# A change to a kernel

A Trainium2 kernel in raw Bass. Each change is traced through the code before it is run; then its result is given, and at the end why.

## The inputs

From the reference program:

~~~python
D_MODEL = 1024
BATCH = 1
SEQ = 256
DEPTH = 1
CHUNK = 64
HEAD_DIM = 64
N_HEADS_A = 8
N_HEADS_B = 8
D_A = N_HEADS_A * HEAD_DIM
D_B = N_HEADS_B * HEAD_DIM
D_MIX = D_A + D_B
N_LEFT_CHUNKS = 8
BAND_CHUNKS = N_LEFT_CHUNKS + 1
REL_CLIP = 128
Q_BLOCK = 128
D_FF = 2816
CONV_WIDTH = 3
LN_EPS = 1e-5
DEEPNORM_ALPHA = (2.0 * DEPTH) ** 0.25
DEEPNORM_BETA = (8.0 * DEPTH) ** -0.25
PROJ_COLS = 3 * D_A + N_HEADS_A + 3 * D_B
SPLITS = (D_A, 2 * D_A, 3 * D_A, 3 * D_A + N_HEADS_A,
          3 * D_A + N_HEADS_A + D_B, 3 * D_A + N_HEADS_A + 2 * D_B)
DEPTH_2 = 2
RET_HEADS = 4
RET_DK = 256
RET_DV = 512
RET_CHUNK = 128
MLA_HEADS = 8
MLA_NOPE = 128
MLA_ROPE = 64
MLA_V = 128
MLA_Q_RANK = 256
MLA_KV_RANK = 256
ATTN_Q_BLOCK = 128
MOBA_HEADS = 16
MOBA_DH = D_MODEL // MOBA_HEADS
MOBA_BLOCK = 256
MOBA_TOPK = 3
MOBA_Q_CHUNK = 32
ROPE_THETA = 10000.0
RMS_EPS = 1e-6
NEG = -1e30
DN_ALPHA = (2.0 * DEPTH_2) ** 0.25
DN_BETA = (8.0 * DEPTH_2) ** -0.25
N_ODD = DEPTH_2 // 2
def setup_inputs(seed=0):
    out = dict(first_inputs(seed))
    for name, value in second_inputs(seed + 1).items():
        if name != "x":
            out[name + "_2"] = value
    return out
def setup_inputs(seed=0):
    import zlib
    import numpy as np
    out = dict(_drawn_inputs(seed))
    spreads = {}
    factors = {'rel_bias': 3.554,
     'conv_b': 6.068,
     'ln2_b': 2.72,
     'q_norm_even_2': 8.0,
     'w_uq_even_2': 2.99,
     'kv_norm_even_2': 8.0}
    for name, (base, spread) in spreads.items():
        noise = np.random.default_rng([zlib.crc32(name.encode()), seed]).standard_normal(out[name].shape)
        drawn = base * np.exp(spread * noise) if base else spread * noise
        out[name] = __import__('jax').numpy.asarray(drawn.astype(out[name].dtype))
    for name, factor in factors.items():
        out[name] = (out[name] * factor).astype(out[name].dtype)
    return out
~~~

## The kernel

This version passes the check below. Parts that the changes do not touch are left out, as marked.

~~~python
from contextlib import ExitStack
import numpy as np
import concourse.bass as bass
from concourse import mybir
ALU = mybir.AluOpType
ACT = mybir.ActivationFunctionType
AX_X = mybir.AxisListType.X
F32 = mybir.dt.float32
F32R = mybir.dt.float32r
I32 = mybir.dt.int32
P = 128
S = 256
NT = S // P
D = 1024
# ... lines 15 to 28 left out
HD = 64
# ... lines 30 to 38 left out
QA, KA, VA, FA, QB, KB, VB = 0, 512, 1024, 1536, 1544, 2056, 2568
# ... lines 40 to 42 left out
def chunks():
    out = []
    def add(name, kind, n_units, src, tiles, who, evac, pick, **kw):
        out.append(dict(name=name, kind=kind, n=n_units, src=src, tiles=tiles, who=who, evac=evac, pick=pick, **kw))
# ... lines 47 to 49 left out
    def feat(name, c0, s, half):
        add(f"{name}{half}", "F", 2, "X", k8, "act", ("copy_feat", name[0], s, 2 * half, 2),
            ("w_in", None, cols(c0 + 256 * half, 256)))
    add("f", "F", 1, "X", k8, "dve", ("forget",), ("w_in", None, None))
    feat("kA", KA, 0, 0)
# ... lines 55 to 62 stand in the diff
        for name, c0 in (("k", KB), ("q", QB)):
            add(f"{name}B1{unit - 2}", "F", 1, "X", k8, "act", ("copy_feat", name, 1, unit, 1),
                ("w_in", None, cols(c0 + P * unit, P)))
    add("out1", "B", 8, "S", k8, "dve", ("norm", 0), ("w_out", k8, None))
# ... lines 67 to 74 left out
    def mla(half):
# ... lines 76 to 78 left out
        heads = range(4 * half, 4 * half + 4)
# ... lines 80 to 86 left out
        for name, c0 in (("k", RK), ("q", RQ)):
# ... lines 88 to 114 left out
    def moba_qk(half, a):
        for name, c0 in (("k", 1024), ("q", 0)):
            add(f"m{name}{half}{a}", "F", 2, "X", k8, "dve", ("rope", name, 1 - half, 2 * a, 64),
                ("w_in_odd", None, [c0 + 512 * half + 256 * a + 64 * h + i for h in range(4) for i in turn_perm]), after_ret=4)
    def moba_gate(half, a):
        add(f"mgt{half}{a}", "F", 2, "X", k8, "dve", ("gate", 1 - half, a),
            ("w_in_odd", None, cols(3072 + 512 * half + 256 * a, 256)), after_ret=4)
    moba_v(0)
# ... lines 123 to 133 stand in the diff
    at, held, n_act, n_dve, u = 0, [None] * 4, 0, 0, 0
    for c, ch in enumerate(out):
        w = width[ch["kind"]]
        if ch.get("in_job"):
            ch["bank"], ch["before"] = 4, {}
        else:
            at = ch.get("at", (at + w - 1) // w * w % 4)
# ... lines 141 to 144 left out
            at = (at + w) % 4
# ... lines 146 to 153 left out
CH = chunks()
BY = {ch["name"]: i for i, ch in enumerate(CH)}
PIECES = [(c, i) for c, ch in enumerate(CH) for i in range(ch["n"])]
NU = len(PIECES)
OVER = {}
# ... lines 159 to 172 left out
JOBS = []
for h in range(8):
    JOBS.append(dict(kind="fox", s=0, h=h, qk=["f", f"kA{h // 4}", f"qA{h // 4}"], v="vA", g=None, tile=h // 2))
for h in range(8):
    u = "0" if h < 4 else f"1{h // 2 - 2}"
    JOBS.append(dict(kind="band", s=1, h=h, qk=[f"kB{u}", f"qB{u}"], v="vB", g=None, tile=4 + h // 2))
for h in range(8):
    JOBS.append(dict(kind="mla", s=0, h=h % 4, qk=["kpe", f"mlaq{h // 4}", f"mlakv{h // 4}"], v=f"mlakv{h // 4}",
                     g=f"mg{h // 4}{h // 2 % 2}", tile=h))
# ... lines 182 to 187 stand in the diff
    return len(TJ) - 1
def plan():
    order, given, pending, turning = [], set(), [], []
# ... lines 191 to 194 left out
    def background():
        if pending and pending[0][0] <= given:
            _, steps, gives = pending.pop(0)
# ... lines 198 to 200 left out
    def require(names):
        while not names <= given:
# ... lines 203 to 205 left out
            need, steps, gives = pending.pop(0)
# ... lines 207 to 221 left out
    def run(name, rate, needs=lambda i: set(), early=0, between=(), tail=(), inside={}):
# ... lines 223 to 271 left out
    def attention(jobs):
        firsts = list(jobs)[::2]
        of = "L1" if firsts[0] < 16 else "L2" if firsts[0] < 24 else "L3"
        def done(p):
# ... lines 276 to 299 stand in the diff
            pending.append((set(), [("pt", p), ("pt", p + 1)], set()))
            pending.append(({JOBS[p]["v"]}, [("pv", p)], set()))
            pending.append((gates(p), [("yout", p)], set()))
            pending.append((set(), [("ylo", p)], done(p)))
            return
        for i, e in enumerate(firsts + [None]):
            p = firsts[i - 1] if i else None
            need, steps = [set() for _ in range(4)], [[] for _ in range(4)]
# ... lines 308 to 321 left out
            gives = set() if p is None else done(p)
# ... lines 323 to 330 left out
        pending.extend((set(), [], set()) for _ in range(3))
# ... lines 332 to 348 left out
    for i, st in enumerate((tok0[0], tok1[0], tok0[1], tok1[1])):
        emit(st)
        if i < 3:
# ... lines 352 to 363 stand in the diff
    run("up01", 0, early=4, between=rest)
    first = [("turn", new_t(("up", t), ("conv", t), False, t, t, 2)) for t in (0, 1)]
    first = [first[0], ("conv", 0), first[1], ("conv", 1), ("gelu", 0)]
# ... lines 367 to 381 left out
    rest = norm_second(1, CH[BY["rv0"]]["u0"] + 4)
# ... lines 383 to 413 left out
    run("out2", 1, lambda i: {f"L2y{i}"}, early=2, tail=turn_x(3, 0), inside={(4, 0): [("load", "ln", 2)]})
    rest = norm_second(2, CH[BY["mv0"]]["u0"] + 4)
    run("mv0", 0, early=4, between=rest)
# ... lines 417 to 423 stand in the diff
    for part_ in ("norm_mean", "norm_scale"):
        for q in range(2):
            emit((part_, 3, 1, q))
    emit(("store",))
    assert not pending, pending
    return order
ORDER = plan()
assert [s[1] for s in ORDER if s[0] == "evac"] == list(range(len(CH)))
# ... lines 432 to 438 stand in the diff
    if step[0] == "mm":
        return [2 * step[2], 2 * step[2] + 1] if step[1] == DOWN else []
    return BANKS[step[0]](step[-1]) if step[0] in BANKS else []
BANK_BEFORE = {}
_last = {}
for _s in ORDER:
    _banks = job_banks(_s)
    if _banks:
        BANK_BEFORE[_s] = sorted({_last[b] for b in _banks if b in _last})
        _last.update({b: _s for b in _banks})
FILLED = {}
_seen = {}
for _s in ORDER:
    if _s[0] == "turn":
        d = TJ[_s[1]]["dst"]
        if d[0] == "S":
            for _i in range(TJ[_s[1]]["tiles"]):
                _seen[("S", d[1] + _i)] = ("turn", _s[1])
        elif d[0] == "X":
            _seen[d] = ("turn", _s[1])
# ... lines 459 to 466 stand in the diff
RET_TURN = {r: max((n for n in RANK if TJ[n]["src"][:2] == ("ry", r)), key=RANK.get) for r in range(4)}
CONST = {}
_at = 0
# ... lines 470 to 494 left out
def build(nc, t):
    with ExitStack() as ctx:
# ... lines 497 to 503 left out
        X = sb("X", [P, KT, 2, S], F32R)
# ... lines 505 to 507 left out
        decay = sb("decay", [P, 4, S])
        ryb = sb("ryb", [P, NT, 512])
        cst = sb("cst", [P, NCONST])
        qT = [sb(f"qT{s}", [P, 4, S]) for s in (0, 1)]
        kT = [sb(f"kT{s}", [P, 4, S]) for s in (0, 1)]
        vv = [sb(f"v{s}", [P, NT, 512]) for s in (0, 1)]
# ... lines 514 to 518 left out
        ptb = sb("ptb", [P, 2, 3 * P])
        ph = sb("ph", [P, 2, 3 * P], F32R)
        small = sb("small", [P, 96])
        tab = sb("tab", [P, 2, 2, S])
        cvp = sb("cvp", [P, 4, 2, FT])
        forgot = [x[:, :, :].rearrange("p t (h s) -> p (t h) s", s=S) for x in (rot, ryb)]
        corner = tab[:, :, :, :].rearrange("p a b (h n) -> p (a b h) n", n=P)
        cum_dram = nc.dram_tensor("cum", (8, S), F32, kind="Internal").ap()
        acc = ctx.enter_context(nc.psum_tensor("acc", [P, 8, 512], F32))
# ... lines 528 to 533 stand in the diff
        bias = gate[:, :, :, :].rearrange("p s t n -> p (s t n)").rearrange("p (h k) -> p h k", h=8)
        conv = [vv[b][:, 0, :].rearrange("p (i s) -> p i s", i=2) for b in (0, 1)]
        gel = [vv[b][:, 1, 0:256] for b in (0, 1)]
        hh = [vv[b][:, 1, 256:512] for b in (0, 1)]
        gateT = gate[:, :, :, :].rearrange("p s t n -> p s (t n)").rearrange("p s (f q) -> p s f q", f=4)
# ... lines 539 to 543 left out
        sin_arg = kT[0][:, 0:2, :]
        cos_arg = kT[0][:, 2:4, :]
        posi = ptb[:, 0, 0:S].bitcast(I32)
# ... lines 547 to 555 stand in the diff
        rstd = small[:, 44:48]
        half_neg = small[:, 48:52]
        ssq = small[:, 56:60]
# ... lines 559 to 561 left out
        ident = const("ident")
        def home(u, parts):
            ring, over = ((w_hi, S_hi), (w_lo, S_lo))[parts == "lo"]
            if u in OVER:
                at = OVER[u][0]
# ... lines 567 to 571 left out
        t_ready, t_hi, t_lo = sem("t_ready"), sem("t_hi"), sem("t_lo")
        sc_ready, max_done, exp_done = sem("sc_ready"), sem("max_done"), sem("exp_done")
        pt_ready, pt_copied, o_ready, y_done = sem("pt_ready"), sem("pt_copied"), sem("o_ready"), sem("y_done")
        p_done, y_hi, y_lo = sem("p_done"), sem("y_hi"), sem("y_lo")
# ... lines 576 to 580 left out
        ln_g_in, ln_b_in, even_in, rg_in = sem("ln_g_in"), sem("ln_b_in"), sem("even_in"), sem("rg_in")
# ... lines 582 to 594 left out
        rope_done = sem("rope_done")
        rv_hi, rp_ready, rp_hi = sem("rv_hi"), sem("rp_ready"), sem("rp_hi")
# ... lines 597 to 601 left out
        ROPES = [c for c, ch in enumerate(CH) if ch["evac"][0] in ("rope", "mla_q")]
# ... lines 603 to 613 left out
        def chunk_waits(eng, c, banks):
            waits = {}
            for b in banks:
# ... lines 617 to 620 left out
                if bank_of(0, b - old["bank"]) < 2 and kind == "norm":
                    waits[pow_in] = POW.index(("norm", old["evac"][1], 0)) + 1
                elif b < 2 and kind == "mla_q":
                    waits[qn_copied] = 1 + old["evac"][1]
                elif b < 2 and kind == "mla_kv":
                    waits[kn_copied] = 1 + old["evac"][1]
# ... lines 627 to 631 left out
            for who, n in waits.items():
                eng.wait_ge(who, n)
        def wait_chunk_evac(eng, name):
            ch = CH[BY[name]]
            eng.wait_ge(evac_act if ch["who"] == "act" else evac_dve, ch["count"])
        def after_waits(eng, ch):
            if ch.get("after_job"):
                eng.wait_ge(y_lo, ch["after_job"] // 2)
            if ch.get("after_ret"):
                eng.wait_ge(ry_done, ch["after_ret"])
        def ret_values(r):
            at = slice(8 + 4 * r, 12 + 4 * r)
# ... lines 644 to 649 stand in the diff
            for before in BANK_BEFORE[step]:
                kind, n = before[0], before[-1]
                if kind == "mm" and n == 0:
                    eng.wait_ge(pow_in, POW.index(("norm", 1, 0)) + 1)
# ... lines 654 to 666 stand in the diff
                    eng.wait_ge(ry_done, n + 1)
                elif TJ[n]["src"][0] == "up":
                    eng.wait_ge(conv_done, TJ[n]["src"][1] + 1)
                elif TJ[n]["split"]:
                    eng.wait_ge(t_lo, SPLIT_RANK[n] + 1)
                else:
                    eng.wait_ge(t_hi, RANK[n] + 1)
        @block.sync
        def _(sp):
            def load_piece(u):
                n = piece_size(u)
                if u >= RAW:
                    sp.wait_ge(lo_done, u - RAW + 1)
                sp.dma_start(raw[:, u % RAW, 0:n], t["w"][u, :, 0:n]).then_inc(landed[u % RAW], 16)
            for step in ORDER:
                if step == ("load", "start"):
                    sp.dma_start(ident, t["const"][:, 0:P]).then_inc(ident_in, 16)
                    for tt, q in ((0, 0), (1, 0), (0, 1), (1, 1)):
                        if (tt, q) == (0, 1):
                            sp.dma_start(raw[:, 0, 512:1024], t["w"][0, :, 512:1024]).then_inc(landed[0], 16)
# ... lines 687 to 689 left out
                        load_piece(u)
                elif step[0] == "split_lo":
                    if len(step) == 2 and step[1] + RAW < NU:
# ... lines 693 to 698 stand in the diff
                        sp.dma_start(bforget, t["b_forget"]).then_inc(bf_in, 16)
                    elif step[1] == 4:
# ... lines 701 to 707 stand in the diff
                        sp.wait_ge(x_ready, 2 * NT * 3 + i + 1)
                        sp.dma_start(t["out"][0, tt * P:(tt + 1) * P, q * 512:(q + 1) * 512],
                                     res[:, tt, q * 512:(q + 1) * 512]).then_inc(stored, 16)
            sp.wait_ge(stored, 16 * 2 * NT)
        @block.tensor
        def _(pe):
# ... lines 714 to 717 left out
            def wait_operand(step, ch, keys):
# ... lines 719 to 721 left out
                else:
                    of = [seen[k] for k in keys]
# ... lines 724 to 726 left out
                    if ys:
                        pe.wait_ge(y_lo, max(ys) + 1)
            def mm(step):
                u, part, whole = step[1], step[2], len(step) == 3
                c, i = PIECES[u]
                ch = CH[c]
                hi, lo = (X_hi, X_lo) if ch["src"] == "X" else (S_hi, S_lo)
                wh, wl = home(u, "hi"), home(u, "lo")
                kind, b0, tiles = ch["kind"], ch["bank"], ch["tiles"]
# ... lines 736 to 794 left out
                    wait_operand(step, ch, [("S", k) for k in tiles])
# ... lines 796 to 805 left out
                else:
                    for x, k in enumerate(tiles):
                        w = slice(x * 512, x * 512 + 512)
                        last = three(acc[:, b0 + 2 + part, :], hi[:, k, part * P:(part + 1) * P],
# ... lines 810 to 817 stand in the diff
                    if BY[name] in ROPES:
                        pe.wait_ge(rope_done, ROPES.index(BY[name]) + 1)
                    elif CH[BY[name]]["evac"][0] != "forget":
                        wait_chunk_evac(pe, name)
                bank_free(pe, step)
                for tt, c0, nk in ((0, 0, P), (1, P, S)):
                    q = slice(tt * P, (tt + 1) * P)
                    last = {}
                    for i in pair:
                        h, dst = JOBS[i]["h"], job[:, i % 2, c0:c0 + nk]
                        rows = slice(64 * (h % 2), 64 * (h % 2) + 64)
                        if kind == "mla":
                            nc.tensor.matmul(dst, qT[s][:, h, q], kT[s][:, h, 0:nk], start=True, stop=False)
                        else:
                            last[i] = nc.tensor.matmul(dst, qT[s][rows, h // 2, q], kT[s][rows, h // 2, 0:nk],
                                                       start=True, stop=True)
                    for i in pair:
                        h, dst = JOBS[i]["h"], job[:, i % 2, c0:c0 + nk]
                        rows = slice(64 * (h % 2), 64 * (h % 2) + 64)
                        if kind == "mla":
                            last[i] = nc.tensor.matmul(dst, qpeT[rows, h // 2, q], kpeT[rows, 0, 0:nk], start=False, stop=True)
                    if tt == 1:
                        for i in pair:
                            last[i].then_inc(sc_ready, 1)
            def pt(step):
                j = step[1]
# ... lines 844 to 857 stand in the diff
                        b, v = ptb[:, (j + i) % 2, :], slice((h + i) * P, (h + i + 1) * P)
                        nc.tensor.matmul(job[:, 3, i * S:(i + 1) * S], vv[s][:, 0, v], b[:, 0:S], start=True, stop=False)
                        last = nc.tensor.matmul(job[:, 3, i * S + P:(i + 1) * S], vv[s][:, 1, v], b[:, S:S + P],
# ... lines 861 to 871 stand in the diff
                kind = tj["src"][0]
                bank_free(pe, step)
                out = place(n)
                if kind == "x":
                    _, tt, q = tj["src"]
# ... lines 877 to 895 left out
                        for i in range(tj["tiles"]):
# ... lines 897 to 941 left out
                elif step[0] == "ret_o":
                    ret_o(step)
        def wait_acc(eng, c):
# ... lines 945 to 953 stand in the diff
                return qpeT[:, :, :]
            if e[1] == "kpe":
                return kpeT[:, :, :]
# ... lines 957 to 962 left out
        def t_dest(n):
            tj = TJ[n]
            d, p = tj["dst"], place(n)
            if d[0] == "X":
                _, tt, q = d
                v = slice(tt * P, (tt + 1) * P)
                return (X_hi[:, 4 * q:4 * q + 4, v], X_lo[:, 4 * q:4 * q + 4, v], p.rearrange("p (k s) -> p k s", k=4))
            nt = tj["tiles"]
            src = p[:, 0:nt * S].rearrange("p (k s) -> p k s", k=nt)
            at = slice(d[-1], d[-1] + nt)
# ... lines 973 to 976 left out
        def _(act):
            def split(u):
# ... lines 979 to 982 left out
                nc.scalar.activation(home(u, "hi")[:, 0:n], raw[:, u % RAW, 0:n], ACT.Copy).then_inc(hi_done, 1)
            def taps(j, up):
# ... lines 985 to 988 left out
                return [nc.scalar.activation(conv[j % 2][:, i, :], up[:, i * S:(i + 1) * S], ACT.Identity,
                                             scale=cvp[:, 2, i, j:j + 1], bias=cvp[:, 3, i, j:j + 1]) for i in range(2)]
            def turn(n):
                if TJ[n]["src"][0] == "up":
                    act.wait_ge(t_ready, RANK[n] + 1)
                    first, last = taps(TJ[n]["src"][1], place(n))
# ... lines 995 to 997 left out
                hi, _, src = t_dest(n)
                act.wait_ge(t_ready, RANK[n] + 1)
                nc.scalar.activation(hi, src, ACT.Copy).then_inc(t_hi, 1)
            def evac(c):
# ... lines 1002 to 1014 left out
                if kind == "copy_feat":
                    _, which, s, first, units = e
                    dst = (qT if which == "q" else kT)[s][:, first:first + units, :]
# ... lines 1018 to 1033 left out
                elif kind == "gate" and len(e) == 3:
                    nc.scalar.activation(gateT[:, e[1], 2 * e[2]:2 * e[2] + 2, :],
                                         acc[:, b0, :].rearrange("p (a s) -> p a s", a=2), ACT.Tanh, scale=0.5).then_inc(th_done, 1)
                elif kind == "gate":
                    nc.scalar.activation(gate[:, e[1], :, :], acc[:, b0:b0 + 2, :], ACT.Tanh, scale=0.5).then_inc(th_done, 1)
# ... lines 1039 to 1054 left out
                elif kind == "conv":
                    j = e[1]
                    wait_acc(act, c)
                    if j >= 4:
                        act.wait_ge(conv_done, j - 1)
                    nc.scalar.activation(rtmp[:, j % 2, :].rearrange("p (i s) -> p i s", i=2), acc[:, b0:b0 + 2, S:2 * S], ACT.Copy)\
# ... lines 1061 to 1069 stand in the diff
                nc.scalar.activation(x[:, P:3 * P], x[:, P:3 * P], ACT.Exp, bias=neg_max[:, b, 1:2], scale=-1.0,
# ... lines 1071 to 1089 stand in the diff
            def ret_hi(r):
                act.wait_ge(rp_ready, r + 1)
                if r >= 1:
                    act.wait_ge(ro_ready, r)
                nc.scalar.activation(ph[:, 0, :], ptb[:, r % 2, :], ACT.Copy).then_inc(rp_hi, 1)
# ... lines 1095 to 1097 left out
            def h_split(j):
                act.wait_ge(h_done, j + 1)
                nc.scalar.activation(S_hi[:, j, :], hh[j % 2], ACT.Copy).then_inc(h_hi, 1)
            act.dma_start(raw[:, 0, 0:512], t["w"][0, :, 0:512]).then_inc(half_landed, 16)
            for step in ORDER:
                if step == ("split_hi", 0, 0):
                    act.wait_ge(half_landed, 16)
                    nc.scalar.activation(w_hi[:, 0, 0:512], raw[:, 0, 0:512], ACT.Copy).then_inc(half_hi, 1)
                elif step == ("split_hi", 0):
                    act.wait_ge(landed[0], 16)
                    nc.scalar.activation(w_hi[:, 0, 512:1024], raw[:, 0, 512:1024], ACT.Copy).then_inc(hi_done, 1)
# ... lines 1109 to 1136 left out
        def _(dve):
# ... lines 1138 to 1147 left out
                nc.vector.tensor_tensor(home(u, "lo")[:, 0:n], raw[:, u % RAW, 0:n],
                                        home(u, "hi")[:, 0:n].bitcast(F32), ALU.subtract).then_inc(lo_done, 1)
# ... lines 1150 to 1180 left out
            def convolve(j, up):
                dve.wait_ge(tap_act, j + 1)
                for lag in (1, 2):
                    for i in range(2):
                        o = conv[j % 2][:, i, lag:S]
                        last = nc.vector.scalar_tensor_tensor(o, up[:, i * S:i * S + S - lag], cvp[:, 2 - lag, i, j:j + 1], o,
# ... lines 1187 to 1190 left out
            def evac(c):
# ... lines 1192 to 1216 left out
                elif kind == "rms":
# ... lines 1218 to 1225 left out
                    for tt in range(NT):
                        for x in range(2):
                            v = slice(x * 256, (x + 1) * 256)
                            last = nc.vector.scalar_tensor_tensor(latent[:, tt, v], latent[:, tt, v],
# ... lines 1230 to 1232 left out
                elif kind == "forget":
                    dve.wait_ge(bf_in, 16)
                    nc.vector.tensor_scalar(fox[:, 0, :], acc[:, b0, 0:S], bforget, None, ALU.add).then_inc(evac_dve, 1)
                elif kind == "conv":
                    both = rtmp[:, e[1] % 2, :].rearrange("p (i s) -> p i s", i=2)
                    dve.wait_ge(half_copied, e[1] - 1)
                    nc.vector.tensor_tensor(both, both, acc[:, b0:b0 + 2, 0:S], ALU.add).then_inc(evac_dve, 1)
            def forgotten():
# ... lines 1241 to 1245 left out
                nc.vector.tensor_scalar(fox[:, 2, :], fox[:, 0, :], -1.0 / SCALE_64, None, ALU.mult).then_inc(cum_ready, 1)
            def fox_mask():
# ... lines 1248 to 1250 left out
                for i in range(2):
                    nc.vector.tensor_tensor(corner[:, 4 * i:4 * i + 4, :], forgot[i][:, :, 0:P], tri, ALU.add)
                    last = nc.vector.tensor_tensor(forgot[i][:, :, P:S], forgot[i][:, :, P:S], tri, ALU.add)
                link(last)
            def rel_bias():
                dve.wait_ge(bias_in, 16)
                dve.wait_ge(const_in, 16)
                band = const("band").unsqueeze(1).to_broadcast([P, 8, P])
                nc.vector.tensor_scalar(bias[:, :, 0:P], bias[:, :, 0:P], 1.0 / SCALE_64, None, ALU.mult)
# ... lines 1260 to 1273 stand in the diff
                first, rest = const("causal")[:, 0:P], const("causal")[:, P:3 * P]
                if jb["kind"] == "band":
# ... lines 1276 to 1286 stand in the diff
                nc.vector.tensor_scalar(x[:, 0:P], x[:, 0:P], rinv[:, b, 0:1], None, ALU.mult)
                nc.vector.tensor_scalar(x[:, P:3 * P], x[:, P:3 * P], rinv[:, b, 1:2], None, ALU.mult)\
                    .then_inc(p_done, 1)
            def yout(j):
                jb = JOBS[j]
# ... lines 1292 to 1310 stand in the diff
            def angles(g):
                if g == 0:
                    dve.wait_ge(pos_in, 16)
# ... lines 1314 to 1330 left out
            def norm_sum(c, tt, q):
                ch = CH[c]
                last = nc.vector.scalar_tensor_tensor(
# ... lines 1334 to 1355 left out
            def norm_mean(l, tt, q):
                v = slice(q * 512, (q + 1) * 512)
                dve.wait_ge(ln_g_in, 16 * (l + 1))
                last = nc.vector.scalar_tensor_tensor(res[:, tt, v], res[:, tt, v], mv[:, tt, 0:1], gb[:, 1, v],
# ... lines 1360 to 1493 left out
    forget = np.zeros((D, P), np.float32)
# ... lines 1495 to 1499 left out
        name, rows, cols = ch["pick"]
# ... lines 1501 to 1506 left out
        kind = ch["kind"]
        if kind in ("F", "W"):
# ... lines 1509 to 1511 left out
        elif kind in ("B", "C"):
# ... lines 1513 to 1518 left out
    at = np.minimum(P + np.arange(P)[:, None] - np.arange(S)[None, :], 128) + 128
# ... lines 1520 to 1546 left out
~~~

## The check

Each version is built for the chip and then run in the instruction-level simulator with its race detector on. The run must end, and the outputs must be finite and agree with the reference within bounds. A version can fail by a data race, a semaphore race, a deadlock, NaN or inf, wrong values, a read of memory that it has not written, or a refusal by the build. The simulator fills memory that was never written with NaN and refuses most reads of bytes that still belong to an earlier tile.

## Change 1, to the kernel above

~~~diff
--- before.py
+++ after.py
@@ -55,8 +55,8 @@
     feat("qA", QA, 0, 0)
     add("vA", "A", 4, "X", k8, "act", ("copy_tok", 0), ("w_in", None, cols(VA, 512)))
     feat("kA", KA, 0, 1)
+    feat("qA", QA, 0, 1)
     feat("kB", KB, 1, 0)
-    feat("qA", QA, 0, 1)
     feat("qB", QB, 1, 0)
     add("vB", "A", 4, "X", k8, "act", ("copy_tok", 1), ("w_in", None, cols(VB, 512)))
     for unit in (2, 3):
@@ -123,11 +123,11 @@
     moba_qk(0, 0)
     moba_gate(0, 0)
     moba_qk(0, 1)
+    moba_qk(1, 0)
     moba_gate(0, 1)
-    moba_qk(1, 0)
+    moba_qk(1, 1)
     moba_v(1)
     moba_gate(1, 0)
-    moba_qk(1, 1)
     moba_gate(1, 1)
     add("out3", "B", 8, "S", k8, "dve", ("norm", 3), ("w_out_odd", k8, None), at=2)
     width = dict(F=1, W=2, A=2, B=4, C=4, Q1=4, Q2=4)
@@ -182,6 +182,8 @@
 for h in range(16):
     JOBS.append(dict(kind="moba", s=1 - h // 8, h=h % 8, qk=[f"mk{h // 8}{h // 4 % 2}", f"mq{h // 8}{h // 4 % 2}"], v=f"mv{h // 8}",
                      g=f"mgt{h // 8}{h // 4 % 2}", tile=h // 2))
+def four(j):
+    return j < 12 or j >= 24
 TJ = []
 def new_t(src, dst, split, bank, needs, tiles=1):
     TJ.append(dict(src=src, dst=dst, split=split, bank=bank, needs=needs, tiles=tiles))
@@ -276,24 +278,43 @@
             return {f"{of}y{JOBS[x]['tile']}" for x in (p, p + 1)}
         def gates(p):
             return {JOBS[x]["g"] for x in (p, p + 1)} - {None}
-        if of != "L2":
-            for i, e in enumerate(firsts):
-                p, o = (firsts[i - 1] if i else None), (firsts[i - 2] if i > 1 else None)
+        def by_four(q, p):
+            s0 = [("scores", q)] + ([] if p is None else [("pv", p)]) + [("soft", q)]
+            units = [s0, [("exp", q), ("soft", q + 1)], [("exp", q + 1), ("soft", q + 2)], [("exp", q + 2), ("soft", q + 3)],
+                     [("exp", q + 3), ("norm", q)], [("norm", q + 1)], [("norm", q + 2), ("pt", q)], [("norm", q + 3), ("pt", q + 1)],
+                     [("pt", q + 2)], [("pt", q + 3)], []]
+            need, gives = [set() for _ in units], [set() for _ in units]
+            need[0] = {name for x in range(q, q + 4) for name in JOBS[x]["qk"]}
+            if p is not None:
+                need[0] |= {JOBS[p]["v"]}
+                units[4].insert(1, ("yout", p))
+                need[4] |= gates(p) | gates(p + 2)
+                units[5].append(("ylo", p))
+                gives[5] |= done(p) | done(p + 2)
+            pending.extend(zip(need, units, gives))
+        if of == "L3":
+            for q in firsts[::2]:
+                by_four(q, None if q == firsts[0] else q - 4)
+            pending.append(({JOBS[q]["v"]}, [("pv", q)], set()))
+            pending.append((gates(q) | gates(q + 2), [("yout", q)], set()))
+            pending.append((set(), [("ylo", q)], done(q) | done(q + 2)))
+            return
+        if of == "L1":
+            for q in (0, 4, 8):
+                by_four(q, q - 4 if q else None)
+            for e in (12, 14):
                 s0, s1, s2, s3 = [("scores", e)], [("exp", e), ("soft", e + 1)], [("exp", e + 1), ("norm", e)], [("norm", e + 1)]
                 need, gives = [set(JOBS[e]["qk"] + JOBS[e + 1]["qk"]), set(), set(), set()], [set() for _ in range(4)]
-                if o is not None:
-                    s0.append(("pv", o))
-                    need[0] |= {JOBS[o]["v"]}
-                    s1.insert(0, ("yout", o))
-                    need[1] |= gates(o)
-                    (s1 if of == "L1" else s3).append(("ylo", o))
-                    gives[1 if of == "L1" else 3] |= done(o)
-                if p is not None:
-                    s2[len(s2) if i < len(firsts) - 1 else 0:0] = [("pt", p), ("pt", p + 1)]
+                if e == 12:
+                    s0.append(("pv", 8))
+                    need[0] |= {JOBS[8]["v"]}
+                    s1.insert(0, ("yout", 8))
+                    s2.append(("ylo", 8))
+                    gives[2] |= done(8) | done(10)
+                else:
+                    s2 += [("pt", 12), ("pt", 13)]
+                    s3.append(("pv", 12))
                 s0.append(("soft", e))
-                if i == len(firsts) - 1:
-                    s3.append(("pv", p))
-                    need[3] |= {JOBS[p]["v"]}
                 pending.extend(zip(need, (s0, s1, s2, s3), gives))
             o, p = firsts[-2:]
             pending.append((gates(o), [("yout", o), ("ylo", o)], done(o)))
@@ -352,12 +373,12 @@
             emit(("warm", i + 1))
         if i == 1:
             split_to(1)
-    for name in ("f", "kA0", "qA0", "vA", "kA1", "kB0"):
+    for name in ("f", "kA0", "qA0", "vA"):
         run(name, 0, inside={(1, 1): [("forgotten",)]} if name == "kA0" else {})
     emit(("bias",))
     attention(range(0, 16))
-    for name in ("qA1", "qB0", "vB", "kB10", "qB10", "kB11", "qB11"):
-        run(name, 1.25)
+    for name in ("kA1", "qA1", "kB0", "qB0", "vB", "kB10", "qB10", "kB11", "qB11"):
+        run(name, 1.25 if "B1" in name else 1.1)
     emit(("load", "ln", 0))
     run("out1", 1.25, lambda i: {f"L1y{i}"}, tail=turn_x(1, 0))
     rest = norm_second(0, CH[BY["up01"]]["u0"] + 3)
@@ -417,7 +438,7 @@
     for name in ("mk00", "mq00", "mgt00"):
         run(name, 0)
     attention(range(24, 40))
-    for name in ("mk01", "mq01", "mgt01", "mk10", "mq10", "mv1", "mgt10", "mk11", "mq11", "mgt11"):
+    for name in ("mk01", "mq01", "mk10", "mq10", "mgt01", "mk11", "mq11", "mv1", "mgt10", "mgt11"):
         run(name, 1)
     emit(("load", "ln", 3))
     run("out3", 1, lambda i: {f"L3y{i}"}, early=2)
@@ -432,7 +453,7 @@
 RANK = {n: i for i, n in enumerate(s[1] for s in ORDER if s[0] == "turn")}
 SPLITS = [s[1] for s in ORDER if s[0] == "turn" and TJ[s[1]]["split"]]
 SPLIT_RANK = {n: i for i, n in enumerate(SPLITS)}
-BANKS = dict(scores=lambda n: [0, 1], pt=lambda n: [2 + n % 2], pv=lambda n: [3], turn=lambda n: [TJ[n]["bank"]],
+BANKS = dict(scores=lambda n: [0, 1, 2] if four(n) else [0, 1], pt=lambda n: [n % 4 if four(n) else 2 + n % 2], pv=lambda n: [3], turn=lambda n: [TJ[n]["bank"]],
              ret_s=lambda n: [0], ret_o=lambda n: [1, 2])
 DOWN = CH[BY["down"]]["u0"]
 def job_banks(step):
@@ -459,8 +480,9 @@
         else:
             assert d[0] == "conv"
     elif _s[0] == "ylo":
-        for _j in (_s[1], _s[1] + 1):
-            _seen[("S", JOBS[_j]["tile"])] = ("y", _s[1] // 2)
+        _last_of = _s[1] + (3 if four(_s[1]) else 1)
+        for _j in range(_s[1], _last_of + 1):
+            _seen[("S", JOBS[_j]["tile"])] = ("y", _last_of // 2)
     elif _s[0] == "mm":
         FILLED[_s] = dict(_seen)
 MN_TURN = [_s[1] for _s in ORDER if _s[0] == "turn" and TJ[_s[1]]["src"][0] == "mn"]
@@ -528,6 +550,7 @@
         job = acc[:, 4:8, :]
         yb = ryb[:, 0, :]
         qpeT, kpeT = peT[:, 0:2, :], peT[:, 2:3, :]
+        ptb2 = decay[:, :, :].rearrange("p h s -> p (h s)")[:, 0:6 * P].rearrange("p (b n) -> p b n", b=2)
         spare = peT[:, :, :].rearrange("p a s -> p (a s)").rearrange("p (b n) -> p b n", b=2)
         X_hi, X_lo = X[:, :, 0, :], X[:, :, 1, :]
         fox = rtmp[:, :, :].rearrange("p t (a s) -> p (t a) s", a=2)
@@ -547,9 +570,9 @@
         posf = ptb[:, 1, 0:S]
         latent = rot
         bforget = small[:, 80:81]
-        neg_max = small[:, 0:4].rearrange("p (b t) -> p b t", b=2)
-        rsum = small[:, 64:68].rearrange("p (b t) -> p b t", b=2)
-        rinv = small[:, 8:12].rearrange("p (b t) -> p b t", b=2)
+        neg_max = small[:, 84:92].rearrange("p (b t) -> p b t", b=4)
+        rsum = small[:, 64:72].rearrange("p (b t) -> p b t", b=4)
+        rinv = small[:, 72:80].rearrange("p (b t) -> p b t", b=4)
         stats = small[:, 12:36].rearrange("p (t q s) -> p t q s", t=2, q=2)
         mv = small[:, 36:40].rearrange("p (t a) -> p t a", t=2)
         rstd_in = small[:, 40:44]
@@ -644,6 +667,15 @@
             return [x[:, at, :].rearrange("p (t a) s -> p t (a s)", a=2) for x in (S_hi, S_lo)]
         def place(n):
             return job[:, TJ[n]["bank"], :]
+        def ptbuf(j):
+            return ptb2[:, j % 2, :] if JOBS[j]["kind"] != "mla" and j // 2 % 2 else ptb[:, j % 2, :]
+        def row(j):
+            return j % 2 if JOBS[j]["kind"] == "mla" else j % 4
+        def logits(j):
+            if four(j):
+                i = j % 4
+                return job[:, 0, i * P:(i + 1) * P], job[:, 1 + i // 2, i % 2 * S:(i % 2 + 1) * S]
+            return job[:, j % 2, 0:P], job[:, j % 2, P:3 * P]
         def probs(j):
             return spare[:, j % 2, :] if JOBS[j]["kind"] != "mla" and j // 2 % 2 else pr[:, j % 2, :]
         def bank_free(eng, step):
@@ -654,13 +686,13 @@
                 elif kind == "mm":
                     wait_chunk_evac(eng, "down")
                 elif kind == "scores":
-                    eng.wait_ge(max_done, n + 2)
+                    eng.wait_ge(max_done, n + (4 if four(n) else 2))
                 elif kind == "pt":
                     eng.wait_ge(pt_copied, n + 1)
                 elif kind == "pv" and JOBS[n]["g"]:
-                    eng.wait_ge(y_done, n // 2 - 7)
+                    eng.wait_ge(y_done, n // 2 - (6 if four(n) else 7))
                 elif kind == "pv":
-                    eng.wait_ge(y_lo, n // 2 + 1)
+                    eng.wait_ge(y_lo, n // 2 + (2 if four(n) else 1))
                 elif kind == "ret_s":
                     eng.wait_ge(rp_ready, n + 1)
                 elif kind == "ret_o":
@@ -693,6 +725,7 @@
                         load_piece(step[1] + RAW)
                     if step[1] == CH[BY["down"]]["u0"] - 24:
                         sp.wait_ge(y_lo, 8)
+                        sp.dma_start(decay[:], t["decay"]).then_inc(even_in, 16)
                         sp.dma_start(posi, t["positions_2"].partition_broadcast(P)).then_inc(pos_in, 16)
                     if step == ("split_lo", 0):
                         sp.dma_start(cst[:, P:], t["const"][:, P:]).then_inc(const_in, 16)
@@ -701,7 +734,6 @@
                         sp.dma_start(bias[:, :, :], t["bias"]).then_inc(bias_in, 16)
                     elif step[1] == 12:
                         sp.dma_start(cvp[:], t["conv"]).then_inc(conv_in, 16)
-                        sp.dma_start(decay[:], t["decay"]).then_inc(even_in, 16)
                 elif step == ("store",):
                     for i in range(2 * NT):
                         tt, q = divmod(i, 2)
@@ -810,8 +842,28 @@
                                      lo[:, k, part * P:(part + 1) * P], wh[:, w], wl[:, w], x == 0, x == 1)
                 if part == 1 and (whole or step[3] == 1):
                     last.then_inc(w_used, 1)
+            def scores_by_four(step):
+                q = step[1]
+                heads = range(q, q + 4)
+                s = JOBS[q]["s"]
+                for name in sorted({name for j in heads for name in JOBS[j]["qk"]}):
+                    if BY[name] in ROPES:
+                        pe.wait_ge(rope_done, ROPES.index(BY[name]) + 1)
+                    elif CH[BY[name]]["evac"][0] != "forget":
+                        wait_chunk_evac(pe, name)
+                bank_free(pe, step)
+                for tt, nk in ((0, P), (1, S)):
+                    for j in heads:
+                        h = JOBS[j]["h"]
+                        rows = slice(64 * (h % 2), 64 * (h % 2) + 64)
+                        last = nc.tensor.matmul(logits(j)[tt], qT[s][rows, h // 2, tt * P:(tt + 1) * P], kT[s][rows, h // 2, 0:nk],
+                                                start=True, stop=True)
+                        if tt == 1:
+                            last.then_inc(sc_ready, 1)
             def scores(step):
                 j = step[1]
+                if four(j):
+                    return scores_by_four(step)
                 pair = (j, j + 1)
                 s, kind = JOBS[j]["s"], JOBS[j]["kind"]
                 for name in JOBS[j]["qk"] + JOBS[j + 1]["qk"]:
@@ -844,14 +896,14 @@
                 pe.wait_ge(p_done, j + 1)
                 bank_free(pe, step)
                 for b in range(3):
-                    last = nc.tensor.transpose(job[:, 2 + j % 2, b * P:(b + 1) * P], probs(j)[:, b * P:(b + 1) * P], ident)
+                    last = nc.tensor.transpose(job[:, j % 4 if four(j) else 2 + j % 2, b * P:(b + 1) * P], probs(j)[:, b * P:(b + 1) * P], ident)
                 last.then_inc(pt_ready, 1)
             def pv(step):
                 j = step[1]
                 jb = JOBS[j]
                 s, h = jb["s"], jb["h"]
                 wait_chunk_evac(pe, jb["v"])
-                pe.wait_ge(pt_copied, j + 2)
+                pe.wait_ge(pt_copied, j + (4 if four(j) else 2))
                 bank_free(pe, step)
                 if jb["kind"] == "mla":
                     for i in (0, 1):
@@ -861,11 +913,11 @@
                                                 start=False, stop=True)
                 else:
                     for tt, q0, b0, n in ((0, 0, 0, S), (1, P, S, P)):
-                        for i in (0, 1):
-                            v = slice((h + i) * HD, (h + i + 1) * HD)
-                            last = nc.tensor.matmul(job[i * HD:(i + 1) * HD, 3, q0:q0 + n], vv[s][:, tt, v],
-                                                    ptb[:, (j + i) % 2, b0:b0 + n], start=tt == 0, stop=tt == 1)
-                last.then_inc(o_ready, 1)
+                        for i in range(4 if four(j) else 2):
+                            v, c0 = slice((h + i) * HD, (h + i + 1) * HD), i // 2 * S + q0
+                            last = nc.tensor.matmul(job[i % 2 * HD:(i % 2 + 1) * HD, 3, c0:c0 + n], vv[s][:, tt, v],
+                                                    ptbuf(j + i)[:, b0:b0 + n], start=tt == 0, stop=tt == 1)
+                last.then_inc(o_ready, 2 if four(j) else 1)
             def turn(step):
                 n = step[1]
                 tj = TJ[n]
@@ -945,9 +997,13 @@
             eng.wait_ge(w_used, CH[c]["u0"] + CH[c]["n"])
         def y_dest(j):
             tile = JOBS[j]["tile"]
-            if JOBS[j]["kind"] == "mla":
+            if JOBS[j]["kind"] == "mla" or four(j):
                 return S_hi[:, tile:tile + 2, :], S_lo[:, tile:tile + 2, :], yb[:, :].rearrange("p (k s) -> p k s", k=2)
             return S_hi[:, tile, :], S_lo[:, tile, :], yb[:, j // 2 % 2 * S:(j // 2 % 2 + 1) * S]
+        def out_of(j):
+            if JOBS[j]["kind"] == "mla" or four(j):
+                return job[:, 3, :].rearrange("p (k s) -> p k s", k=2)
+            return job[:, 3, 0:S]
         def rope_dest(c):
             e = CH[c]["evac"]
             if e[0] == "mla_q":
@@ -1061,9 +1117,12 @@
                         .then_inc(half_copied, 1)
             def exp(j):
                 act.wait_ge(max_done, j + 1)
-                if j >= 2:
+                if four(j) and j not in (24, 25):
+                    if j >= 4:
+                        act.wait_ge(p_done, j - 3)
+                else:
                     act.wait_ge(p_done, j - 1)
-                b = j % 2
+                b = row(j)
                 x = probs(j)
                 nc.scalar.activation(x[:, 0:P], x[:, 0:P], ACT.Exp, bias=neg_max[:, b, 0:1], scale=-1.0,
                                      accum_out=rsum[:, b, 0:1])
@@ -1071,19 +1130,22 @@
                                      accum_out=rsum[:, b, 1:2]).then_inc(exp_done, 1)
             def pt(j):
                 act.wait_ge(pt_ready, j + 1)
-                if j >= 2:
-                    act.wait_ge(o_ready, j // 2)
+                if j >= 4:
+                    act.wait_ge(o_ready, j // 4 * 2 if four(j) else j // 2)
                 if j in (24, 25):
                     act.wait_ge(ro_ready, 4)
-                nc.scalar.activation(ptb[:, j % 2, :], job[:, 2 + j % 2, 0:3 * P], ACT.Copy).then_inc(pt_copied, 1)
+                elif j in (26, 27):
+                    act.wait_ge(rp_ready, 4)
+                nc.scalar.activation(ptbuf(j), job[:, j % 4 if four(j) else 2 + j % 2, 0:3 * P], ACT.Copy).then_inc(pt_copied, 1)
             def yout(j):
                 hi, _, y = y_dest(j)
+                n = 2 if four(j) else 1
                 if JOBS[j]["g"]:
-                    act.wait_ge(y_done, j // 2 - 7)
-                    nc.scalar.activation(hi, y, ACT.Copy).then_inc(y_hi, 1)
+                    act.wait_ge(y_done, j // 2 + n - 8)
+                    nc.scalar.activation(hi, y, ACT.Copy).then_inc(y_hi, n)
                 else:
-                    act.wait_ge(o_ready, j // 2 + 1)
-                    nc.scalar.activation(hi, job[:, 3, 0:S], ACT.Copy).then_inc(y_hi, 1)
+                    act.wait_ge(o_ready, j // 2 + n)
+                    nc.scalar.activation(hi, out_of(j), ACT.Copy).then_inc(y_hi, n)
             def up_taps(j):
                 act.wait_ge(evac_dve, CH[BY[f"up{j}"]]["count"])
                 taps(j, rtmp[:, j % 2, :])[1].then_inc(tap_act, 1)
@@ -1260,14 +1322,14 @@
                 link(nc.vector.scalar_tensor_tensor(bias[:, :, P:S], bias[:, :, P:S], 1.0 / SCALE_64, band, ALU.mult, ALU.add))
             def soft(j):
                 jb = JOBS[j]
-                b = j % 2
-                dve.wait_ge(sc_ready, j + 1)
+                b = row(j)
+                dve.wait_ge(sc_ready, j // 4 * 4 + 4 if four(j) else j + 1)
                 if jb["kind"] == "mla" or j in (24, 25):
                     dve.wait_ge(pt_ready, j - 1)
                 elif j >= 4:
                     dve.wait_ge(pt_ready, j - 3)
                 x = probs(j)
-                sc = job[:, b, 0:3 * P]
+                sc = logits(j)
                 scale = SCALE_MLA if jb["kind"] == "mla" else SCALE_64
                 if j == 0:
                     dve.wait_ge(const_in, 16)
@@ -1276,11 +1338,11 @@
                     first, rest = bias[:, jb["h"], P:S], bias[:, jb["h"], :]
                 elif jb["kind"] == "fox":
                     first, rest = corner[:, jb["h"], :], forgot[jb["h"] // 4][:, jb["h"] % 4, :]
-                nc.vector.tensor_tensor_reduce(x[:, 0:P], sc[:, 0:P], first, -scale, 3e38, ALU.add, ALU.min, neg_max[:, b, 0:1])
-                nc.vector.tensor_tensor_reduce(x[:, P:3 * P], sc[:, P:3 * P], rest, -scale, 3e38, ALU.add, ALU.min,
+                nc.vector.tensor_tensor_reduce(x[:, 0:P], sc[0], first, -scale, 3e38, ALU.add, ALU.min, neg_max[:, b, 0:1])
+                nc.vector.tensor_tensor_reduce(x[:, P:3 * P], sc[1], rest, -scale, 3e38, ALU.add, ALU.min,
                                                neg_max[:, b, 1:2]).then_inc(max_done, 1)
             def norm(j):
-                b = j % 2
+                b = row(j)
                 dve.wait_ge(exp_done, j + 1)
                 link(nc.vector.reciprocal(rinv[:, b, :], rsum[:, b, :]))
                 x = probs(j)
@@ -1292,19 +1354,19 @@
                 if not jb["g"]:
                     return
                 _, _, y = y_dest(j)
-                dve.wait_ge(o_ready, j // 2 + 1)
+                n = 2 if four(j) else 1
+                dve.wait_ge(o_ready, j // 2 + n)
                 dve.wait_ge(y_lo, j // 2)
-                wait_chunk_evac(dve, JOBS[j + 1]["g"])
-                if jb["kind"] == "mla":
-                    o, g = job[:, 3, :].rearrange("p (k s) -> p k s", k=2), gateT[:, jb["s"], jb["h"]:jb["h"] + 2, :]
-                else:
-                    o, g = job[:, 3, 0:S], gateT[:, jb["s"], jb["h"] // 2, :]
-                nc.vector.scalar_tensor_tensor(y, o, 0.5, g, ALU.mult, ALU.mult).then_inc(y_done, 1)
+                wait_chunk_evac(dve, JOBS[j + 2 * n - 1]["g"])
+                at = jb["h"] if jb["kind"] == "mla" else jb["h"] // 2
+                nc.vector.scalar_tensor_tensor(y, out_of(j), 0.5, gateT[:, jb["s"], at:at + 2, :], ALU.mult, ALU.mult)\
+                    .then_inc(y_done, n)
             def ylo(j):
                 hi, lo, y = y_dest(j)
-                dve.wait_ge(y_hi, j // 2 + 1)
-                nc.vector.tensor_tensor(lo, y if JOBS[j]["g"] else job[:, 3, 0:S], hi.bitcast(F32), ALU.subtract)\
-                    .then_inc(y_lo, 1)
+                n = 2 if four(j) else 1
+                dve.wait_ge(y_hi, j // 2 + n)
+                nc.vector.tensor_tensor(lo, y if JOBS[j]["g"] else out_of(j), hi.bitcast(F32), ALU.subtract)\
+                    .then_inc(y_lo, n)
             def h_split(j):
                 dve.wait_ge(h_hi, j + 1)
                 nc.vector.tensor_tensor(S_lo[:, j, :], hh[j % 2], S_hi[:, j, :].bitcast(F32), ALU.subtract).then_inc(h_lo, 1)
~~~

### Trace

1. The diff, hunk by hunk.
 - `chunks()`: `qA1` moves before `kB0`, and moba q/k chunks move before gates.
 - `four(j)` is new: true for jobs 0–11 and 24–39.
 - `by_four`: a schedule of 11 units per four jobs; jobs 12–15 keep the pair schedule.
 - `run` lists reordered; `attention(range(0, 16))` queued after `vA`.
 - `BANKS`: scores take job banks 0,1,2; `pt` takes bank `n % 4`; `pv` stays in bank 3.
 - `_seen`: `y` key is now the last pair of the four.
 - `ptb2` is a view of `decay`; the `decay` load moves behind `y_lo >= 8`.
 - `neg_max` 84:92, `rsum` 64:72, `rinv` 72:80 in `small` (96 columns).
 - `ptbuf`, `row`, `logits` are new; `bank_free` counts change.
 - `scores_by_four`, `pt`, `pv`: four heads; `o_ready` rises by 2.
 - `y_dest`, `out_of`, `exp`, `pt`, `yout`, `soft`, `norm`, `ylo`: four-wide forms, with `y_done`, `y_hi`, `y_lo` rising by 2.

2. `small` layout. The new ranges 64:72, 72:80 and 84:92 are disjoint, and `bforget` is 80:81. The printed `ssq` starts at 56 and takes four columns, to 60. No printed overlap follows; lines 559 to 561 are left out.

3. Do the semaphore totals agree across the mix of widths? In L1 `pv(0)`, `pv(4)`, `pv(8)` raise `o_ready` to 2, 4, 6; `pv(12)` and `pv(14)` give 7 and 8. `pt(4)` waits `4 // 4 * 2 = 2`, and `pt(12)` waits `12 // 2 = 6`. MLA brings the count to 12, and `pv(24)` to 14, which is what `pt(28)` asks. `y_done` is 4 after MLA and 6 after `yout(24)`; the scalar side waits `12 + 2 - 8 = 6`. The counts agree.

4. Can the bank waits form a cycle? `scores(4)` needs `pt_copied` for jobs 0, 1, 2, whose `pt` steps stand in units 6 to 8 of the earlier group. `pt(7)` uses bank 3 after `pv(0)` and needs `y_lo >= 0 // 2 + 2 = 2`; `("ylo", 0)` sits in unit 5, ahead of `pt(7)` in unit 9. `pt(13)` needs `y_lo >= 6`, given by `ylo(8)` in the third unit of e=12, and `pt(13)` is in e=14. Each producer is scheduled earlier on these printed paths.

5. Are the four probability buffers free when rewritten? `soft(4)` writes `pr[:, 0]` and waits `pt_ready >= 1`, so the transpose of job 0 has read it. `soft(6)` writes `spare[:, 0]` with `pt_ready >= 3`. `exp(4)` rewrites `rsum` row 0 after `p_done >= 1`, when `norm(0)` has finished. For 24 and 25 the older stricter waits remain.

6. `ptb2` in `decay`. In L1 the scalar engine writes it at jobs 2, 3, 6, 7, 10, 11, 14, 15. The load overwrites it after `sp.wait_ge(y_lo, 8)`, which implies that the L1 `pv` steps have ended. For 26 and 27 `act.wait_ge(rp_ready, 4)` guards the retention reader. Where `even_in` is awaited is left out.

7. `scores_by_four`, matmul writes. For q=0, tt=0, heads 0 to 3 all write job bank 0, at columns 0, 128, 256 and 384. Head 0 contracts rows 0–63, head 1 rows 64–127. Thus two row tiles write all four quadrants of one bank, with no wait between. The earlier form sent job i to bank `i % 2`, one row tile per bank. The Trainium skill, in its PSUM page, says two TensorE writes from different row tiles into one bank and quadrant can collide and that software must keep them apart. This is a real hardware hazard. Whether the simulator's detector treats two instructions of one in-order queue as a conflict is not shown. It remains a possible data race.

8. Do the score matmuls damage each other through the written-bits? Each is `start=True, stop=True`, and nothing accumulates afterwards, so a cleared bit there costs no data.

9. `pv` for four heads, now with the loop `for tt, q0, b0, n in ((0, 0, 0, S), (1, P, S, P))` outside and `for i in range(4 ...)` inside. With j=0 the issue order in bank 3 is:
 - tt=0, i=0: partitions 0–63, columns 0–255, `start=True`.
 - tt=0, i=1: partitions 64–127, columns 0–255, `start=True`.
 - tt=0, i=2: partitions 0–63, columns 256–511, `start=True`.
 - tt=0, i=3: partitions 64–127, columns 256–511, `start=True`.
 - tt=1, i=0: partitions 0–63, columns 128–255, `start=False`; then i=1, 2, 3 likewise.

10. Do the groups of i=0 and i=2 stay independent? The Trainium skill's PSUM page states that a starting matmul clears the bits of the whole 2 KiB bank over the quadrants written, leaving data in place. Bank 3 is 512 fp32, so i=0 and i=2 share bank and quadrants 0 and 1. The start of i=2 clears the bits that i=0 set at columns 0–255. Then i=0, tt=1 comes with `start=False`, finds clear bits at columns 128–255, and overwrites instead of adding. The same befalls i=1 through i=3. Groups i=2 and i=3 keep their bits and add correctly.

11. Was that so before? With `for i in (0, 1)` the two groups occupied different quadrants, so their open groups were independent. The four-wide form alone puts two open groups into one bank and quadrant set.

12. Size of the error. For heads h and h+1 of every four, queries 128–255 lose the contribution of keys 0–127 (`vv[s][:, 0, v]`) and keep only that of keys 128–255. The normalised weights then sum to less than one. This strikes fox heads 0, 1, 4, 5, band heads 0 and 1, and half of the sixteen moba heads. All values remain finite, as every operand was written. No later line restores the lost sum: `yout` and `ylo` read `out_of(j)` as it stands.

13. Remaining places. `out_of` reads 512 columns of bank 3, all written by tt=0 (256 + 256). `y_dest` covers two tiles, and `yb` is 512 wide. `gateT[:, s, at:at + 2, :]` with `at = h // 2` in {0, 2} stays within four. The gate wait uses `j + 3`. No further fault appears there.

14. Weighing. The accumulation fault in `pv` occurs on every schedule, from `pv(0)`, since TensorE matmuls land in issue order. The shared bank of two row tiles in `scores_by_four` comes earlier in time but rests on whether it is detected. The forecast is that the run ends with finite, wrong outputs.

Verdict before the run: it gives wrong values (chance of passing: 4 in 100).

### Result

The version failed with a data race.

~~~text
PsumBankConflict: PSUM bank conflict (core 0): PE WRITE(acc) and the earlier PE WRITE(acc) both use PSUM bank 4, partitions 0-31, and nothing orders them: the earlier instruction is PE instruction #204 and engine PE is only synchronized with PE instructions through #143. PSUM collision: two Tensor Engine matmuls from different row tiles (stationary operands at SBUF partitions 0 and 64, tiling mode 64x128) write the same PSUM bank quadrant (partitions 0-127 and 0-127) without ordering. The PE array runs different row tiles of one tiling mode concurrently; on trn2 this is NRT error 1004 (PSUM_COLLISION) at 4 or more fp32 columns per matmul and silently wrong sums at 1-2 columns.
Prior Instruction I-792 :  PE Matmult wait:S[t_lo]>=2 out=[dt.float32@acc_set+2048:[[4096, 128], [1, 128]]] in=[dt.float32@kT0_set:[[1024, 64], [1, 128]], dt.float32@qT0_set:[[1024, 64], [1, 128]]] start_tensor_calc=True stop_tensor_calc=True tile_size=(64, 128) tile_position=(0, 0) 
Current Instruction I-793 :  PE Matmult out=[dt.float32@acc_set+2176:[[4096, 128], [1, 128]]] in=[dt.float32@kT0_set+65536:[[1024, 64], [1, 128]], dt.float32@qT0_set+65536:[[1024, 64], [1, 128]]] start_tensor_calc=True stop_tensor_calc=True tile_size=(64, 128) tile_position=(64, 0) 
~~~

## Trying a fix

Step 7 found it: #204 at `kT0_set+65536` (rows 64) meets I-792 (row 0) in bank 4, job bank 0. The tt=1 banks mix row tiles too. A repair must separate or order them. Step 10's open `pv` groups can be closed in pairs.

~~~diff
--- before.py
+++ after.py
@@ -675,5 +675,5 @@
             if four(j):
                 i = j % 4
-                return job[:, 0, i * P:(i + 1) * P], job[:, 1 + i // 2, i % 2 * S:(i % 2 + 1) * S]
+                return job[:, 0, i * P:(i + 1) * P], job[:, 1 + i % 2, i // 2 * S:(i // 2 + 1) * S]
             return job[:, j % 2, 0:P], job[:, j % 2, P:3 * P]
         def probs(j):
@@ -853,12 +853,15 @@
                         wait_chunk_evac(pe, name)
                 bank_free(pe, step)
-                for tt, nk in ((0, P), (1, S)):
-                    for j in heads:
-                        h = JOBS[j]["h"]
-                        rows = slice(64 * (h % 2), 64 * (h % 2) + 64)
-                        last = nc.tensor.matmul(logits(j)[tt], qT[s][rows, h // 2, tt * P:(tt + 1) * P], kT[s][rows, h // 2, 0:nk],
-                                                start=True, stop=True)
-                        if tt == 1:
-                            last.then_inc(sc_ready, 1)
+                for odd in (0, 1):
+                    if odd:
+                        pe.wait_ge(sc_ready, q + 2)
+                    for tt, nk in ((0, P), (1, S)):
+                        for j in (q + odd, q + odd + 2):
+                            h = JOBS[j]["h"]
+                            rows = slice(64 * (h % 2), 64 * (h % 2) + 64)
+                            last = nc.tensor.matmul(logits(j)[tt], qT[s][rows, h // 2, tt * P:(tt + 1) * P],
+                                                    kT[s][rows, h // 2, 0:nk], start=True, stop=True)
+                            if tt == 1:
+                                last.then_inc(sc_ready, 1)
             def scores(step):
                 j = step[1]
@@ -913,9 +916,10 @@
                                                 start=False, stop=True)
                 else:
-                    for tt, q0, b0, n in ((0, 0, 0, S), (1, P, S, P)):
-                        for i in range(4 if four(j) else 2):
-                            v, c0 = slice((h + i) * HD, (h + i + 1) * HD), i // 2 * S + q0
-                            last = nc.tensor.matmul(job[i % 2 * HD:(i % 2 + 1) * HD, 3, c0:c0 + n], vv[s][:, tt, v],
-                                                    ptbuf(j + i)[:, b0:b0 + n], start=tt == 0, stop=tt == 1)
+                    for i0 in ((0, 2) if four(j) else (0,)):
+                        for tt, q0, b0, n in ((0, 0, 0, S), (1, P, S, P)):
+                            for i in (i0, i0 + 1):
+                                v, c0 = slice((h + i) * HD, (h + i + 1) * HD), i // 2 * S + q0
+                                last = nc.tensor.matmul(job[i % 2 * HD:(i % 2 + 1) * HD, 3, c0:c0 + n], vv[s][:, tt, v],
+                                                        ptbuf(j + i)[:, b0:b0 + n], start=tt == 0, stop=tt == 1)
                 last.then_inc(o_ready, 2 if four(j) else 1)
             def turn(step):
~~~

Job banks 1 and 2 each hold one row tile. In bank 0 the odd heads wait for `sc_ready >= q + 2`, exactly both even heads, since `sc_ready` stands at q before each group; `soft` still waits for all four. In `pv` the first pair closes before the second starts, so cleared bits lose nothing. The totals are unchanged. The main risk is a hidden fault in left-out lines, such as the waits on `even_in` or the columns of `small`. Chance of passing: 77 in 100.

The patched version passed the check.

The patched version passed the check in the simulator and was not run on a chip. It cures both faults, but `pv` alone was never tested. The wait puts every matmul of the odd heads after all those of the even heads. Job bank 0 needs that order; the `tt` 1 matmuls, now in job banks 1 and 2 by parity, do not. "#204 at `kT0_set+65536`" is false: #204 is the earlier one, I-792, at `kT0_set`.

## Why change 1 failed

Two TensorE matmuls from different row tiles of one tiling mode may not write one bank and quadrant at the same time, and the hardware does not keep them apart: software must. The rule is in the message and in the PSUM page of the Trainium skill.

Before the change, `job[:, i % 2, c0:c0 + nk]` gave each parity its own bank. A chip would be harmed too: at 128 columns the page reports error 1004.

The trace in hindsight. Step 7 found the right pair and bank, then left the matter open with "Whether the simulator's detector treats two instructions of one in-order queue as a conflict is not shown." The printed text indeed does not show that, but the race detector was on, and the rule that the step cites leaves it to software to keep row tiles apart, while the code has no wait between these matmuls.

Step 14 then ranked it below `pv`, although `scores(0)` comes before `pv(0)` and the collision needs no special schedule. Its forecast that the run ends with finite, wrong outputs was therefore false. Step 7 also stopped at `tt` 0: `job[:, 1 + i // 2, ...]` repeats the fault in job banks 1 and 2.

Steps 9 to 12 are sound on the printed rule and describe a second fault. No run showed it, since the race came first. The patched version closes the groups of i=0 and i=1 before those of i=2 and i=3 start.

To carry over. When a change packs several matmul outputs into one PSUM bank, list for each output its row tile (the operands' start partition), bank and quadrants. Treat two row tiles of one tiling mode in one bank and quadrant with no ordering between them as a conflict, even on one TensorE queue.
